# A change to a kernel

A Trainium2 kernel in Tile. Each change is traced through the code before it is run; then its result is given, and at the end why.

## The inputs

From the reference program:

~~~python
D_MODEL = 1024
BATCH = 1
SEQ = 512
DEPTH = 1
GRID_W = 64
CTX_LEN = 256
N_MIXERS = 2
N_A_LAYERS = (DEPTH + N_MIXERS - 1) // N_MIXERS
N_B_LAYERS = DEPTH // N_MIXERS
POOL_WINDOWS = (2, 4, 8, 16)
POOL_GROUPS = 4
POOL_GROUP_DIM = D_MODEL // POOL_GROUPS
NA_HEADS = 16
NA_HEAD_DIM = D_MODEL // NA_HEADS
WIN_H = 8
WIN_W = 16
COL_BAND = 2 * WIN_W
D_FF = 2816
CONV_W = 3
ADA_CHUNKS = 6
EPS = 1e-6
NEG_INF = -1e30
DEPTH_2 = 2
CHUNK = 64
Q_BLOCK = 128
N_HEADS = 16
HEAD_DIM = 64
D_ATT = N_HEADS * HEAD_DIM
SSM_GROUP = 16
D_SSM = D_MODEL
N_GROUPS = D_SSM // SSM_GROUP
STATE = 64
_FF_RAW = -(-8 * D_MODEL // 3)
D_FF_2 = -(-_FF_RAW // 256) * 256
N_FOX = (DEPTH_2 + 1) // 2
N_S5 = DEPTH_2 // 2
DT_MIN = 1e-3
DT_MAX = 1e-1
_drawn_inputs = setup_inputs
def setup_inputs(seed=0):
    out = dict(first_inputs(seed))
    for name, value in second_inputs(seed + 1).items():
        if name != "x":
            out[name + "_2"] = value
    return out
def setup_inputs(seed=0):
    import zlib
    import numpy as np
    out = dict(_drawn_inputs(seed))
    spreads = {}
    factors = {'ffn_conv_b': 3.846,
     'fox_q_gain_2': 4.061,
     'fox_k_gain_2': 4.102,
     's5_lam_re_2': 200.0,
     'mix_post_gain_2': 2.757,
     'ffn_post_gain_2': 3.717,
     's5_log_dt_2': 37.28,
     's5_lam_im_2': 34.456,
     's5_b_re_2': 48.048,
     's5_b_im_2': 48.224,
     's5_c_re_2': 48.864,
     's5_c_im_2': 48.12}
    for name, (base, spread) in spreads.items():
        noise = np.random.default_rng([zlib.crc32(name.encode()), seed]).standard_normal(out[name].shape)
        drawn = base * np.exp(spread * noise) if base else spread * noise
        out[name] = jnp.asarray(drawn.astype(out[name].dtype))
    for name, factor in factors.items():
        out[name] = (out[name] * factor).astype(out[name].dtype)
    return out
~~~

## The kernel

This version passes the check below. Parts that the changes do not touch are left out, as marked.

~~~python
from contextlib import ExitStack
import numpy as np
import concourse.bass as bass
import concourse.tile as tile
from concourse import mybir
from concourse._compat import with_exitstack
F32 = mybir.dt.float32
F32R = mybir.dt.float32r
I32 = mybir.dt.int32
AF = mybir.ActivationFunctionType
ALU = mybir.AluOpType
PSUM = bass.MemoryType.PSUM
S = 512
D = 1024
KD = 8
# ... lines 16 to 18 left out
NW = 8
RAW = 3
NSLOT = 51
HALF = 256
# ... lines 23 to 31 left out
class Weights:
    def __init__(self, k, units):
        self.k, self.units = k, units
        self.nd = self.np = self.ng = self.freed = 0
        self.raw, self.ready = [], []
        self.limit = len(units)
    def dma(self):
        while self.nd < min(len(self.units), self.limit) and self.nd - self.np < RAW:
            ap = self.units[self.nd]
            t = self.k.wp.tile([128, 1024], F32, name="raw", tag="raw", bufs=RAW)
            t = t[:, :ap.shape[1]]
            self.k.nc.sync.dma_start(t, ap)
            self.raw.append(t)
            self.nd += 1
    def prep(self):
# ... lines 47 to 50 left out
        hi = self.k.wp.tile([128, 1024], F32R, name="whi", tag="whi", bufs=NW)[:, :n]
        lo = self.k.wp.tile([128, 1024], F32R, name="wlo", tag="wlo", bufs=NW)[:, :n]
        nc.scalar.activation(hi, t, AF.Copy)
        nc.vector.tensor_tensor(lo, t, hi.bitcast(F32), op=ALU.subtract)
# ... lines 55 to 57 left out
    def fill(self):
        while self.np < min(len(self.units), self.limit, self.freed + NW):
            self.prep()
    def get(self):
        assert self.ready, "weights not ready"
        self.ng += 1
        return self.ready.pop(0)
# ... lines 65 to 68 left out
class Kern:
    def __init__(self, ctx, tc, a):
        self.tc, self.nc, self.a, self.ctx = tc, tc.nc, a, ctx
        nc = self.nc
        self.cp = ctx.enter_context(tc.tile_pool(name="cp", bufs=1))
        self.wp = ctx.enter_context(tc.tile_pool(name="wp", bufs=1))
        self.xp = ctx.enter_context(tc.tile_pool(name="xp", bufs=1))
        self.pp = ctx.enter_context(tc.tile_pool(name="pp", bufs=8, space=PSUM))
        self.sp = None
        self.dram = ctx.enter_context(tc.tile_pool(name="dr", bufs=1, space=bass.MemoryType.DRAM))
        self.bg = []
    def ps(self, name="ps"):
        return self.pp.tile([128, 512], F32, name=name, tag="ps", bufs=8)
    def s(self, name="s", dt=F32):
        return self.sp.tile([128, 512], dt, name=name, tag="s")
    def small(self, shape, name, dt=F32, bufs=2):
        return self.cp.tile(shape, dt, name=name, tag=name, bufs=bufs)
    def col(self, name, i):
        if name == "g2p":
            return self.g2p[:, i:i + 1]
        o, w = _COLS[name]
        assert i < w
        return self.cols[:, o + i:o + i + 1]
    def cslice(self, name):
        o, w = _COLS[name]
        return self.cols[:, o:o + w]
# ... lines 95 to 99 left out
    def split(self, src, hi, lo):
        self.nc.scalar.activation(hi, src, AF.Copy)
        self.nc.vector.tensor_tensor(lo, src, hi.bitcast(F32), op=ALU.subtract)
    def consts(self):
# ... lines 104 to 108 left out
        self.ones = self.cp.tile([128, 2], F32, name="ones")
# ... lines 110 to 116 left out
    def sums(self, ps, ssq, tts):
        for t in tts:
            self.nc.tensor.matmul(ps[:, t:t + 1], ssq[:, t * 128:(t + 1) * 128], self.ones[:, 0:1],
                                  start=True, stop=True)
    def rsqrt(self, src, n, out, mean, eps):
# ... lines 122 to 126 left out
        ts, tt, stt = nc.vector.tensor_scalar, nc.vector.tensor_tensor, nc.vector.scalar_tensor_tensor
# ... lines 128 to 148 left out
    def boundary(self, fin, post, pre, nxt):
# ... lines 150 to 153 left out
        ssq = self.s("ssq")
        H = (slice(0, HALF), slice(HALF, S))
        def evac(m, h, ps):
            c = slice(0, S) if h is None else H[h]
            pc = slice(0, S) if h is None else slice(0, HALF)
# ... lines 159 to 171 left out
        last = list(range(KD - sk, KD))
# ... lines 173 to 177 left out
        sps = self.ps("sums")
        bps = self.ps("bc")
# ... lines 180 to 200 left out
        ssq2 = self.s("ssq2")
        if nxt is not None:
            nxt.begin()
            uh = [self.s("uh", F32R) for _ in range(KD)]
            ul = [self.s("ul", F32R) for _ in range(KD)]
# ... lines 206 to 274 left out
    def rs_bc(self, rs):
# ... lines 276 to 278 left out
        self.nc.scalar.activation(t, p, AF.Copy)
        return t
class FFN:
# ... lines 282 to 285 left out
    def begin(self):
        k = self.k
        self.gu = [k.w.get() for _ in range(4)]
        self.gp = [k.ps("grp") for _ in range(4)]
    def group(self, kk, h):
        c = slice(0, S) if h is None else (slice(0, HALF), slice(HALF, S))[h]
        uh, ul = self.u
        for (wh, wl), p in zip(self.gu, self.gp):
            w = slice(kk * 128, (kk + 1) * 128)
            self.k.mm3(p[:, c], wh[:, w], wl[:, w], uh[kk][:, c], ul[kk][:, c], kk == 0, kk == KD - 1)
    def up(self, wu, p):
        uh, ul = self.u
        for kk in range(KD):
            w = slice(kk * 128, (kk + 1) * 128)
            self.k.mm3(p, wu[0][:, w], wu[1][:, w], uh[kk], ul[kk], kk == 0, kk == KD - 1)
    def evac(self, m, pg, pv, quick):
        k, nc = self.k, self.k.nc
        h = k.s("h")
        if self.conv:
            acc = []
            for j, p in ((0, pg), (22, pv)):
                t = k.s("cv")
                nc.scalar.activation(t, p, AF.Identity, bias=k.col("conv_b", j + m),
                                     scale=k.col("conv_w", 44 + j + m))
                nc.vector.scalar_tensor_tensor(t[:, 1:S], p[:, 0:S - 1], k.col("conv_w", j + m), t[:, 1:S],
                                               op0=ALU.mult, op1=ALU.add)
                nc.vector.scalar_tensor_tensor(t[:, 0:S - 1], p[:, 1:S], k.col("conv_w", 88 + j + m),
                                               t[:, 0:S - 1], op0=ALU.mult, op1=ALU.add)
                acc.append(t)
            g = k.s("gl")
            nc.scalar.activation(g, acc[0], AF.Gelu_apprx_tanh)
            v = acc[1]
        else:
# ... lines 319 to 321 left out
            nc.scalar.activation(g, t, AF.Silu)
# ... lines 323 to 326 left out
        k.split(h, hh, hl)
        self.h.append((hh, hl))
    def dthunk(self, w, p, j, c, n):
        def f():
            hh, hl = self.h[j]
            ws = slice(j * 128, (j + 1) * 128)
            self.k.mm3(p, w[0][:, ws], w[1][:, ws], hh[:, c], hl[:, c], j == 0, j == n - 1)
        return f
    def run(self):
# ... lines 336 to 338 left out
        for part, n in enumerate(PARTS):
# ... lines 340 to 346 left out
            for i, m in enumerate(ms):
                pg, pv = k.ps("pg"), k.ps("pv")
                self.up(k.w.get(), pg)
                self.up(k.w.get(), pv)
                if part == 0 and i == 0 and not self.conv:
                    self.rsb = k.rs_bc(self.rs)
                pend.append((m, pg, pv))
# ... lines 354 to 360 left out
            y = [k.s("yp") for _ in range(KD)] if part == 0 else self.y
            def yev(mm, p):
                if part == 0:
                    nc.scalar.activation(y[mm], p, AF.Copy)
# ... lines 365 to 367 left out
            w0, w1 = k.w.get(), k.w.get()
            p0, p1 = k.ps("py"), k.ps("py")
            c = slice(0, S)
# ... lines 371 to 376 left out
            for mm in range(2, KD):
                w = k.w.get()
                p = k.ps("py")
                for j in range(n):
                    self.dthunk(w, p, j, c, n)()
                yev(mm, p)
            self.y = y
        self.skew = 4
        self.fw = {}
    def thunks(self, m, h, p):
        k = self.k
        if m not in self.fw:
            self.fw[m] = k.w.get()
        n = PARTS[-1]
        c = slice(0, S) if h is None else (slice(0, HALF), slice(HALF, S))[h]
        pc = slice(0, S) if h is None else slice(0, HALF)
        return [self.dthunk(self.fw[m], p[:, pc], j, c, n) for j in range(n)]
    def retire(self, m):
        if m < KD - self.skew:
            self.k.w.retire(1)
        elif m == KD - 1:
            self.k.w.retire(self.skew)
    def fin(self):
        return Fin(self)
class Fin:
    def __init__(self, f):
        self.f, self.skew, self.y = f, f.skew, f.y
    def psum(self, m):
        return self.f.k.ps()
    def thunks(self, m, h, p):
        return self.f.thunks(m, h, p)
    def retire(self, m):
        self.f.retire(m)
    def evac(self, y, c, ps, pc):
        self.f.k.nc.vector.tensor_tensor(y[:, c], y[:, c], ps[:, pc], op=ALU.add)
# ... lines 412 to 656 stand in the diff
        self.skew, self.y = 4, None
        self.w, self.p, self.done = {}, {}, {}
    def psum(self, m):
        if m not in self.p:
            self.p[m] = self.k.ps("po")
        return self.p[m]
    def mv(self, t, h):
        if not self.perm:
            return t if h is None else t[:, h * HALF:(h + 1) * HALF]
        if h is None:
            return t
        return t.rearrange("p (t j) -> p t j", t=8)[:, :, h * 32:(h + 1) * 32]
    def thunks(self, m, h, p, n=KD):
        if m not in self.w:
            self.w[m] = self.k.w.get()
        wh, wl = self.w[m]
        out = p if h is None else p[:, 0:HALF]
        def f(kk):
            ws = slice(kk * 128, (kk + 1) * 128)
            zh, zl = self.z[kk]
            self.k.mm3(out, wh[:, ws], wl[:, ws], self.mv(zh, h), self.mv(zl, h), kk == 0, kk == KD - 1)
        n0 = self.done.get(m, 0) if h is None else 0
        r = [lambda kk=kk: f(kk) for kk in range(n0, n)]
        if h is None:
            self.done[m] = n
        return r
    def retire(self, m):
        if m < KD - self.skew:
            self.k.w.retire(1)
        elif m == KD - 1:
            self.k.w.retire(self.skew)
    def evac(self, y, c, ps, pc):
        if self.perm:
            nj = (pc.stop - pc.start) // 8
            o = y[:, c].rearrange("p (j t) -> p j t", t=8)
            i = ps[:, pc].rearrange("p (t j) -> p j t", j=nj)
            self.k.nc.scalar.activation(o, i, AF.Copy)
        else:
            self.k.nc.scalar.activation(y[:, c], ps[:, pc], AF.Copy)
class Fox:
# ... lines 697 to 699 left out
    def begin(self):
        k = self.k
        self.gu = [k.w.get() for _ in range(4)]
        self.gp = [k.ps("grp") for _ in range(4)]
    def group(self, kk, h):
        uh, ul = self.u
        mm = self.k.nc.tensor.matmul
        for t in ((0, 1), (2, 3))[h] if h is not None else range(4):
            tc = slice(t * 128, (t + 1) * 128)
            for c in range(2):
                wh, wl = self.gu[2 * c + kk // 4]
                ws = slice((kk % 4) * 256, (kk % 4 + 1) * 256)
                out = self.gp[t][:, c * 256:(c + 1) * 256]
                first, last = kk == 0, kk == KD - 1
                mm(out, uh[kk][:, tc], wh[:, ws], start=first and c == 0, stop=False, skip_group_check=True)
                mm(out, uh[kk][:, tc], wl[:, ws], start=False, stop=False, skip_group_check=True)
                mm(out, ul[kk][:, tc], wh[:, ws], start=False, stop=last, skip_group_check=True)
# ... lines 717 to 722 left out
    def tok(self, us, t, out, n=256):
        uh, ul = self.u
        tc = slice(t * 128, (t + 1) * 128)
        for kk in range(KD):
            rh, rl = self.wslice(us, kk, n)
            self.k.mm3(out, uh[kk][:, tc], ul[kk][:, tc], rh, rl, kk == 0, kk == KD - 1)
    def chunk(self, nu, ev, n=256):
        st = {}
        def f(t):
            k = self.k
            if t == 0:
                st["u"] = [k.w.get() for _ in range(nu)]
            if n > 256:
                p = k.ps("pc")
                self.tok(st["u"], t, p[:, 0:n], n)
                ev(t, p)
            else:
                if t % 2 == 0:
                    st["p"] = k.ps("pc")
# ... lines 742 to 749 left out
    def qk_ev(self, pr):
        k, nc = self.k, self.k.nc
        def ev(t, p):
            if t == 0:
                self.qr[pr] = [k.s("qr") for _ in range(2)]
            o = self.qr[pr][t // 2][:, (t % 2) * 256:(t % 2 + 1) * 256]
            nc.scalar.activation(o, p, AF.Copy, scale=self.rs[:, t:t + 1])
# ... lines 757 to 759 left out
    def qk_norm(self, pr):
        k, nc = self.k, self.k.nc
        ss = k.small([128, 16], "qss", bufs=2)
        r = k.small([128, 16], "qrn", bufs=2)
# ... lines 764 to 771 left out
        for i in range(2):
            v = qr[i].rearrange("p (a d) -> p a d", d=64)
            nc.vector.tensor_tensor(v, v, r[:, 8 * i:8 * i + 8, None].to_broadcast([128, 8, 64]), op=ALU.mult)
    def qk_tr(self, pr):
        k, nc = self.k, self.k.nc
        qr = self.qr.pop(pr)
        out = []
        for j in range(2):
# ... lines 780 to 783 left out
            hi, lo = k.s("qkh", F32R), k.s("qkl", F32R)
            g = (self.qg8 if j == 0 else k.col("kg", 0))
            nc.scalar.activation(hi, p, AF.Copy, scale=g)
            nc.vector.scalar_tensor_tensor(lo, p, g, hi.bitcast(F32), op0=ALU.mult, op1=ALU.subtract)
            out += [hi, lo]
# ... lines 789 to 810 left out
        nc.scalar.activation(e, e, AF.Exp, scale=-1.0)
        nc.scalar.activation(l, e, AF.Ln, bias=k.ones[0:16, 0:1])
        nc.vector.tensor_tensor(z, z, l, op=ALU.subtract)
        on = k.s("fo")[0:16, :]
        nc.gpsimd.memset(on, 1.0)
        c = k.s("fc")[0:16, :]
        nc.vector.tensor_tensor_scan(c, on, z, 0.0, op0=ALU.mult, op1=ALU.add)
        nc.scalar.activation(e, c, AF.Copy, scale=-1.0)
# ... lines 819 to 825 left out
    SEG = ((0, 0, 128), (0, 128, 384), (1, 0, 384), (2, 0, 512))
# ... lines 827 to 840 left out
        self.bias[h] = b3
    def sc(self, h):
# ... lines 843 to 859 left out
        bias = self.bias.pop(h)
        for b in range(4):
# ... lines 862 to 864 left out
            nc.vector.tensor_tensor_reduce(out=s3[i][:, c0:c1], in0=p3[i][:, o:o + n], in1=bias[i][:, c0:c1],
                                           op0=ALU.add, op1=ALU.max, scale=1.0, scalar=-3.0e38,
                                           accum_out=mx[:, b:b + 1])
            nc.vector.tensor_scalar(nm[:, b:b + 1], mx[:, b:b + 1], -1.0, None, op0=ALU.mult)
            nc.scalar.activation(s3[i][:, c0:c1], s3[i][:, c0:c1], AF.Exp, bias=nm[:, b:b + 1],
                                 accum_out=rsum[:, b:b + 1])
# ... lines 871 to 876 left out
    def tr(self, h):
        k, nc = self.k, self.k.nc
        s3 = self.p.pop(h)
        ps = [k.ps("ptr") for _ in range(3)]
        pt = [k.s("pT") for _ in range(3)]
        for j in range(4):
            i, o = ((0, 0), (1, 0), (2, 0), (1, 384))[j]
            for b in range(j, 4):
                si, c0, _ = self.SEG[b]
# ... lines 886 to 929 left out
    def og_tr(self, g):
        k, nc = self.k, self.k.nc
        og = self.og.pop(g)
        for f in range(2):
# ... lines 934 to 937 left out
            hi, lo = k.s("ogh", F32R), k.s("ogl", F32R)
# ... lines 939 to 942 left out
        self.qr, self.qkT, self.v, self.ck, self.bias = {}, {}, {}, {}, {}
# ... lines 944 to 1014 left out
class S5Prep:
# ... lines 1016 to 1022 left out
        self.first = [self.init0, self.init1, self.init2]
        self.todo = [lambda i=i: self.piece(i) for i in range(18)]
        self.st, self.bc = {}, {}
# ... lines 1026 to 1079 left out
        nc.scalar.activation(sn, sn, AF.Sin, scale=-1.0, bias=self.hpi)
# ... lines 1081 to 1087 left out
    def init2(self):
        k, nc = self.k, self.k.nc
        tt = nc.vector.tensor_tensor
# ... lines 1091 to 1095 left out
        tt(t[1], lre, lre, op=ALU.mult)
        tt(t[2], lim, lim, op=ALU.mult)
        tt(t[1], t[1], t[2], op=ALU.add)
        nc.vector.reciprocal(t[1], t[1])
        tt(t[2], nre, lre, op=ALU.mult)
        tt(t[3], aim, lim, op=ALU.mult)
        tt(t[2], t[2], t[3], op=ALU.add)
        tt(self.zr, t[2], t[1], op=ALU.mult)
        tt(t[2], aim, lre, op=ALU.mult)
        tt(t[3], nre, lim, op=ALU.mult)
        tt(t[2], t[2], t[3], op=ALU.subtract)
        tt(self.zi, t[2], t[1], op=ALU.mult)
    def elem(self, i):
# ... lines 1109 to 1115 left out
        ar, ai = wc[:, 0:256], wc[:, 256:512]
        bc = self.bc.pop(i)
# ... lines 1118 to 1141 left out
        g(q(ar), bb(br), n8(0), op=ALU.mult)
        g(q(t4), bb(bi), n8(1), op=ALU.mult)
        g(ar, ar, t4, op=ALU.subtract)
# ... lines 1145 to 1155 left out
    def mats(self, i):
# ... lines 1157 to 1162 left out
        for h in range(2):
            hr = slice(64 * h, 64 * h + 64)
            for ri, c in ((0, cr), (1, ci)):
                src = c[hr].rearrange("p (r x) -> p r x", r=2)[:, :, 16:144]
# ... lines 1167 to 1175 left out
        ks = k.s("s5ks")[0:16, :].rearrange("p (r h x) -> p r h x", r=2, h=2)
# ... lines 1177 to 1184 left out
        ks = ks.rearrange("p r h x -> p (r h) x")
# ... lines 1186 to 1191 left out
class S5:
# ... lines 1193 to 1232 left out
    def sv(self, m):
# ... lines 1234 to 1247 left out
        tt, gt = nc.vector.tensor_tensor, nc.gpsimd.tensor_tensor
        ar, ai, br, bi = a[:, 0:256], a[:, 256:512], b[:, 0:256], b[:, 256:512]
        tt(ar, vr, c, op=ALU.mult)
        tt(br, vi, s, op=ALU.mult)
        tt(ai, vi, c, op=ALU.mult)
        tt(bi, vr, s, op=ALU.mult)
        tt(ar, ar, br, op=ALU.add)
        tt(ai, ai, bi, op=ALU.subtract)
        nc.vector.tensor_tensor_scan(br, d0, ar, 0.0, op0=ALU.mult, op1=ALU.add)
# ... lines 1257 to 1263 left out
        gt(ar, br, c, op=ALU.mult)
        gt(ai, br, s, op=ALU.mult)
        tt(w1, bi, s, op=ALU.mult)
        tt(w2, bi, c, op=ALU.mult)
# ... lines 1268 to 1294 left out
    def gelu(self, m):
# ... lines 1296 to 1298 left out
        hi, lo = k.s("yh", F32R), k.s("yl", F32R)
# ... lines 1300 to 1303 left out
        for kk in ks:
# ... lines 1305 to 1307 left out
    def glu_ev(self, m, p):
# ... lines 1309 to 1312 left out
        nc.scalar.activation(t, p, AF.Tanh, scale=0.5)
        nc.vector.scalar_tensor_tensor(t, t, 1.0, y, op0=ALU.add, op1=ALU.mult)
        hi, lo = k.s("zh", F32R), k.s("zl", F32R)
        nc.scalar.activation(hi, t, AF.Copy, scale=0.5)
        nc.vector.scalar_tensor_tensor(lo, t, 0.5, hi.bitcast(F32), op0=ALU.mult, op1=ALU.subtract)
# ... lines 1318 to 1384 left out
def ffn_units(up, down):
    u = []
    m = 0
    for p, n in enumerate(PARTS):
        for _ in range(n):
            u += [up[m, 0], up[m, 1]]
            m += 1
        for yy in range(KD):
            u.append(down[p][yy])
    return u
def prestart(k, nxt, pre):
    nc = k.nc
    nxt.begin()
    uh = [k.s("uh", F32R) for _ in range(KD)]
    ul = [k.s("ul", F32R) for _ in range(KD)]
    nxt.u = (uh, ul)
    ssq = k.s("ssq2")
    for i in range(KD):
        g = k.col(*pre(i))
        nc.scalar.activation(uh[i], k.x[i], AF.Copy, scale=g)
        nc.vector.scalar_tensor_tensor(ul[i], k.x[i], g, uh[i].bitcast(F32), op0=ALU.mult, op1=ALU.subtract)
        if i == 0:
            nc.scalar.activation(ssq, k.x[i], AF.Square)
        else:
            q = k.s("sq")
            nc.scalar.activation(q, k.x[i], AF.Square)
            nc.gpsimd.tensor_tensor(ssq, ssq, q, op=ALU.add)
        nxt.group(i, None)
    sp2 = k.ps("sums2")
    k.sums(sp2, ssq, (0, 1, 2, 3))
    nxt.rs = k.small([128, 4], "rs")
# ... lines 1416 to 1418 left out
def body(ctx, tc, a, phases):
    k = Kern(ctx, tc, a)
    units = []
    for ph in phases:
        if ph == "p1":
            units += [a["pool"][i] for i in range(2)]
            units += ffn_units(a["f1_up"], [a["f1_d%d" % p] for p in range(len(PARTS))])
        if ph == "m0":
            units += list_units(a["fox_qk"], 8, 2)[:4] + [a["fox_v0"][:, :816], a["fox_v0"][:, 816:1632],
                                                           a["fox_v0"][:, 1632:]]
            for kind, i in (("q", 2), ("q", 3), ("v", 1), ("q", 4), ("q", 5), ("g", 0), ("v", 2), ("q", 6),
# ... lines 1430 to 1432 left out
                units += [t[i][:, 0:1024], t[i][:, 1024:2048]]
            units += [a["fox_out"][m] for m in range(8)]
        if ph == "m1":
            for nm in ("s5_win", "s5_glu", "s5_wout"):
                units += [a[nm][m] for m in range(8)]
        if ph in ("w0", "w1"):
            i = int(ph[1])
            units += ffn_units(a["sw_up"][i], [a["sw_d%d" % p][i] for p in range(len(PARTS))])
    k.w = Weights(k, units)
    with tc.manual_schedule():
        k.consts()
        k.load_x()
        k.sp = ctx.enter_context(tc.tile_pool(name="sp", bufs=NSLOT))
        if "m1" in phases:
            k.prep = S5Prep(k)
            if "w0" not in phases:
                for f in k.prep.first + k.prep.todo:
                    f()
            elif "p1" not in phases:
                k.bg += k.prep.first
        objs = [make(k, ph) for ph in phases]
        if phases[0] == "p1":
            Start(k).run(objs[0])
            if "m1" in phases:
                k.bg += k.prep.first
        else:
            k.w.fill()
            prestart(k, objs[0], objs[0].pre)
        for o, nx, ph in zip(objs, objs[1:] + [None], phases):
            if ph == "w0" and "m1" in phases:
                k.bg += k.prep.todo
            o.run()
            while k.bg:
                k.step()
            k.boundary(o.fin(), o.post, nx and nx.pre, nx)
def list_units(t, n, parts):
    r = []
    for i in range(n):
        w = t[i].shape[1] // parts
        r += [t[i][:, j * w:(j + 1) * w] for j in range(parts)]
    return r
def make(k, ph):
    i = int(ph[1])
    if ph == "p1":
        o = FFN(k, True)
        o.post = lambda j: ("g2p", j)
# ... lines 1479 to 1485 left out
def cols_array(ins):
    v = np.zeros((128, NCOLS), np.float32)
    def put(name, arr, off=0):
        o, w = _COLS[name]
        arr = np.asarray(arr).reshape(-1, 128).T
        v[:, o + off:o + off + arr.shape[1]] = arr
    put("c", ins["c"])
    put("ada_b", ins["ada_b"])
    for n, s in (("mix_pre", "mix_pre_g"), ("mix_post", "mix_post_g"), ("ffn_pre", "ffn_pre_g"),
                 ("ffn_post", "ffn_post_g"), ("pool_scale", "pool_scale"), ("conv_w", "ffn_conv_w"),
                 ("conv_b", "ffn_conv_b"), ("pre2", "mix_pre_gain_2"), ("post2", "mix_post_gain_2"),
                 ("fpre2", "ffn_pre_gain_2"), ("fpost2", "ffn_post_gain_2")):
        put(n, ins[s])
    put("qg", np.concatenate([np.asarray(ins["fox_q_gain_2"]).ravel()] * 2))
    put("kg", np.concatenate([np.asarray(ins["fox_k_gain_2"]).ravel()] * 2))
    return v
def up_units(g, u):
    r = [np.asarray(w).reshape(8, 128, 22, 128).transpose(2, 1, 0, 3).reshape(22, 128, 1024) for w in (g, u)]
    return np.ascontiguousarray(np.stack(r, 1))
def down_units(w):
    out = []
    h0 = 0
    for n in PARTS:
        b = np.asarray(w)[h0 * 128:(h0 + n) * 128].reshape(n, 128, 8, 128).transpose(2, 1, 0, 3)
        out.append(np.ascontiguousarray(b.reshape(8, 128, n * 128)))
        h0 += n
    return out
def ssm_order():
    return np.arange(128).reshape(8, 16).T.ravel()
def tok_units(w):
    w = np.asarray(w)
    return w.reshape(8, 128, w.shape[1]).transpose(1, 0, 2).reshape(128, -1)
def sq_units(w):
# ... lines 1519 to 1525 stand in the diff
    e = np.zeros((4, 16), np.float32)
# ... lines 1527 to 1533 stand in the diff
        f["f1_d%d" % p] = d
    w = np.asarray(ins["fox_w_in_2"])[0]
    f["fox_qk"] = np.stack([tok_units(np.concatenate([w[:, i * 128:(i + 1) * 128],
                                                      w[:, 1024 + i * 128:1024 + (i + 1) * 128]], 1)) for i in range(8)])
    f["fox_v0"] = tok_units(np.concatenate([w[:, 2048:2304], w[:, 4096:4112]], 1))
    f["fox_v"] = np.stack([tok_units(w[:, 2048 + i * 256:2048 + (i + 1) * 256]) for i in range(1, 4)])
    f["fox_g"] = np.stack([tok_units(w[:, 3072 + i * 256:3072 + (i + 1) * 256]) for i in range(4)])
    f["fox_out"] = sq_units(np.asarray(ins["fox_w_out_2"])[0])
    i8 = lambda n: np.asarray(ins[n])[0]
    cpt = lambda v: v.reshape(32, 2, 64).transpose(1, 2, 0).reshape(128, 32)
    f["s5_par"] = np.ascontiguousarray(np.concatenate(
        [cpt(i8("s5_lam_re_2")), cpt(i8("s5_lam_im_2")),
         cpt(np.broadcast_to(i8("s5_log_dt_2")[:, None], (64, 64)))], 1))
    b4 = [i8(n).reshape(32, 2, 64, 16).transpose(1, 2, 0, 3).reshape(128, 32, 16) for n in ("s5_b_re_2", "s5_b_im_2")]
    c4 = [i8(n).transpose(0, 2, 1).reshape(32, 2, 64, 16).transpose(1, 2, 0, 3).reshape(128, 32, 16)
          for n in ("s5_c_re_2", "s5_c_im_2")]
    f["s5_bc"] = np.ascontiguousarray(np.stack(b4 + c4, 1).reshape(128, 4, 16, 32).transpose(2, 0, 1, 3).reshape(16, 128, 128))
    f["s5_d"] = np.ascontiguousarray(i8("s5_d_2").reshape(64, 16).T)
    row = np.concatenate([np.arange(1, 65), np.arange(9), [0.0], np.ones(63)]).astype(np.float32)
    f["s5_cst"] = np.ascontiguousarray(np.broadcast_to(row, (128, 137)))
    for n, w in (("s5_win", "s5_w_in_2"), ("s5_glu", "s5_w_glu_2"), ("s5_wout", "s5_w_out_2")):
        o = (np.arange(8)[:, None] * 128 + ssm_order()[None]).ravel()
        m = i8(w)
        if n != "s5_wout":
            m = m[:, o]
        if n != "s5_win":
            m = m[o]
        f[n] = sq_units(m)
    f["bf"] = np.ascontiguousarray(np.asarray(ins["fox_b_f_2"]).reshape(16, 1))
    f["x"] = np.ascontiguousarray(np.asarray(ins["x"])[0].T.reshape(8, 128, 512).transpose(1, 0, 2))
    f["cols"] = cols_array(ins)
    f["ident"] = np.eye(128, dtype=np.float32)
    f["sw_up"] = np.stack([up_units(ins["ffn_w_gate_2"][i], ins["ffn_w_up_2"][i]) for i in range(2)])
    d = [down_units(ins["ffn_w_down_2"][i]) for i in range(2)]
# ... lines 1568 to 1570 left out
def kernel(**inputs):
# ... lines 1572 to 1584 left out
    return np.ascontiguousarray(y.transpose(1, 0, 2).reshape(1024, 512).T)[None]
~~~

## The check

Each version is built for the chip and then run in the instruction-level simulator with its race detector on. The run must end, and the outputs must be finite and agree with the reference within bounds. A version can fail by a data race, a semaphore race, a deadlock, NaN or inf, wrong values, a read of memory that it has not written, or a refusal by the build. The simulator fills memory that was never written with NaN and refuses most reads of bytes that still belong to an earlier tile. Tile gives a tile its slot at its first write; tiles of one tag take their slots in the order in which the code first writes them, while other ready work may be reordered; a deadlock over slots is found when the kernel is built. The race detector takes semaphore waits and drains, with what follows from them, as order. Queue order serves between TensorE's matmuls and transposes, except in the row-tile case below; on another engine it does not order a compute instruction's write after an earlier compute instruction's read, whatever the distance. It also counts as data races, when nothing orders them, two engines on one PSUM bank and 32-partition quadrant, reads included; two matmuls from different row tiles of one tiling mode into one bank and quadrant; and two Pool instructions in which different Q7 cores both read or both write the same 16 partitions, the cores being counted from each operand's start partition. A wait on an engine's compute instruction covers its earlier compute instructions. Most reads of SBUF or PSUM bytes last written under another tensor's name are refused, padding included.

## Change 1, to the kernel above

~~~diff
--- before.py
+++ after.py
@@ -412,245 +412,279 @@
 class Start:
     def __init__(self, k):
         self.k = k
-    def more(self, n):
+    def issue(self, n):
         k = self.k
-        for j, kk in self.queue[:n]:
-            t = [k.s("ada") for _ in range(2)]
-            for i in range(2):
-                k.nc.sync.dma_start(t[i], k.a["ada"][j, kk][:, i * 512:(i + 1) * 512])
-            self.pc[j, kk] = t
+        for j, i, pe in self.queue[:n]:
+            if pe:
+                t = k.wp.tile([128, 1024], F32, name="adap", tag="raw", bufs=RAW)
+            else:
+                t = k.wp.tile([128, 1024], F32, name="adad", tag="wlo", bufs=NW)
+            k.nc.sync.dma_start(t, k.a["ada_p" if pe else "ada_d"][j, i])
+            self.pc[j, i, pe] = t
         self.queue = self.queue[n:]
-    def ada_dve(self, j, kk, first):
+    def dots(self, t, col):
+        for i in range(2):
+            self.k.nc.vector.tensor_tensor_reduce(out=t[i], in0=t[i], in1=self.csb[i], op0=ALU.mult, op1=ALU.add,
+                                                  scale=1.0, scalar=0.0, accum_out=self.dc[:, i, col:col + 1])
+    def dve(self, j, i):
+        t = self.pc.pop((j, i, False))
+        self.dots([t[:, 0:512], t[:, 512:1024]], j * 8 + 4 + i)
+    def pe(self, j, i):
+        k, nc = self.k, self.k.nc
+        if i == 0:
+            self.row[j] = k.ps("ar")
+        t = self.pc.pop((j, i, True))
+        for h in range(2):
+            kk = 2 * i + h
+            nc.tensor.matmul(self.row[j][0:1, :], self.cs[:, kk:kk + 1], t[:, h * 512:(h + 1) * 512],
+                             start=kk == 0, stop=kk == 7)
+        if i == 3:
+            r = k.s("arow")
+            nc.scalar.activation(r[0:1, :], self.row.pop(j)[0:1, :], AF.Copy)
+            self.arow[j] = r
+    def pcols(self, j):
+        k, nc = self.k, self.k.nc
+        p = k.ps("ac")
+        r = self.arow.pop(j)
+        for i in range(4):
+            nc.tensor.matmul(p[:, i:i + 1], r[0:1, i * 128:(i + 1) * 128], k.ones[0:1, 0:1], start=True, stop=True)
+        c = slice(j * 8, j * 8 + 4)
+        nc.vector.tensor_tensor(self.mods[:, c], p[:, 0:4], k.cslice("ada_b")[:, c], op=ALU.add)
+    def dcols(self, j, n):
         nc = self.k.nc
-        t = self.pc[j, kk]
-        if first:
-            self.acc[j] = [self.k.s("acc") for _ in range(2)]
-        for a, w in zip(self.acc[j], t):
-            if first:
-                nc.vector.tensor_scalar(a, w, self.cs[:, kk:kk + 1], None, op0=ALU.mult)
-            else:
-                nc.vector.scalar_tensor_tensor(a, w, self.cs[:, kk:kk + 1], a, op0=ALU.mult, op1=ALU.add)
-        self.more(1)
-    def ada_pe(self, j, ks):
-        k, nc = self.k, self.k.nc
-        p = [k.ps("ar") for _ in range(2)]
-        for kk in ks:
-            for i in range(2):
-                nc.tensor.matmul(p[i][0:1, :], self.cs[:, kk:kk + 1], self.pc[j, kk][i],
-                                 start=kk == ks[0], stop=kk == ks[-1])
-            self.more(1)
-        r = [k.s("arow") for _ in range(2)]
-        for i in range(2):
-            nc.scalar.activation(r[i][0:1, :], p[i][0:1, :], AF.Copy)
-        self.row[j] = r
-    def ada_cols(self, j, last=None):
-        k, nc = self.k, self.k.nc
-        p = k.ps("ac")
-        srcs = []
-        if j in self.acc:
-            srcs.append((self.acc.pop(j), 128, self.k.ones[:, 0:1]))
-        if j in self.row:
-            srcs.append((self.row.pop(j), 1, self.k.ones[0:1, 0:1]))
-        if last is not None:
-            srcs.append((self.pc[j, last], 128, self.cs[:, last:last + 1]))
-        for n, (t, kr, o) in enumerate(srcs):
-            for i in range(8):
-                nc.tensor.matmul(p[:, i:i + 1], t[i // 4][0:kr, i % 4 * 128:(i % 4 + 1) * 128], o, start=(n == 0 and i == 0),
-                                 stop=n == len(srcs) - 1, skip_group_check=True)
-        nc.vector.tensor_tensor(self.mods[:, j * 8:(j + 1) * 8], p[:, 0:8], k.cslice("ada_b")[:, j * 8:(j + 1) * 8],
-                                op=ALU.add)
+        c = slice(j * 8 + 8 - n, j * 8 + 8)
+        nc.vector.tensor_tensor(self.mods[:, c], self.dc[:, 0, c], self.dc[:, 1, c], op=ALU.add)
+        nc.vector.tensor_tensor(self.mods[:, c], self.mods[:, c], self.k.cslice("ada_b")[:, c], op=ALU.add)
     def mod(self, j):
         return self.mods[:, j * 8:(j + 1) * 8]
-    def sumsq(self, tiles, adds):
-        k, nc = self.k, self.k.nc
-        ssq = k.s("ssq")
-        nc.scalar.activation(ssq, tiles[0], AF.Square)
-        for t in tiles[1:]:
-            q = k.s("sq")
-            nc.scalar.activation(q, t, AF.Square)
-            adds(ssq, ssq, q, op=ALU.add)
-        return ssq
-    def norm(self, ssq):
-        k = self.k
+    def norm(self, parts):
+        k, nc = self.k, self.k.nc
         sp = k.ps("sums")
-        k.sums(sp, ssq, range(4))
+        for t in range(4):
+            for i, q in enumerate(parts):
+                nc.tensor.matmul(sp[:, t:t + 1], q[:, t * 128:(t + 1) * 128], k.ones[:, 0:1],
+                                 start=i == 0, stop=i == len(parts) - 1)
         r = k.small([128, 4], "rs")
         for g in k.rsqrt(sp[:, 0:4], 4, r, 1.0 / D, EPS):
             g()
         p = k.ps("bc")
         k.bcast(p, r, range(4))
         return p
-    def mix(self, i):
+    def square(self, i, src):
+        k, nc = self.k, self.k.nc
+        q = k.s("sq")
+        nc.scalar.activation(q, src, AF.Square)
+        if i in (0, 1, 7):
+            self.sq.append(q)
+        elif i % 2 == 0:
+            nc.gpsimd.tensor_tensor(self.sq[0], self.sq[0], q, op=ALU.add)
+        else:
+            nc.vector.tensor_tensor(self.sq[1], self.sq[1], q, op=ALU.add)
+    def window(self, i, eng):
         k, nc = self.k, self.k.nc
         g = i // 2
         w = 2 << g
-        tt = nc.gpsimd.tensor_tensor if i in (4, 6) else nc.vector.tensor_tensor
-        u = self.u[i]
-        sc = k.wp.tile([128, 1024], F32, name="win", tag="whi", bufs=NW)
-        a = sc[:, 0:512 + 16]
-        b = k.wp.tile([128, 1024], F32, name="win2", tag="whi", bufs=NW)[:, 0:528] if w > 2 else None
-        lo, hi = 1, 527
-        if w > 2:
+        tt = eng.tensor_tensor
+        u = self.xr[i]
+        out = k.s("win")
+        e = w // 2
+        ec = self.edge[:, 16 * g:16 * g + 16]
+        if w == 2:
+            tt(out[:, 1:512], u[:, 0:511], u[:, 1:512], op=ALU.add)
+            tt(out[:, 0:1], u[:, 0:1], ec[:, 0:1], op=ALU.mult)
+        else:
+            a = k.wp.tile([128, 1024], F32, name="win", tag="whi", bufs=NW)[:, 0:528]
+            b = k.wp.tile([128, 1024], F32, name="win2", tag="whi", bufs=NW)[:, 0:528] if w > 4 else None
+            lo, hi = 1, 527
             nc.gpsimd.memset(a[:, 0:8], 0.0)
             nc.gpsimd.memset(a[:, 521:528], 0.0)
-        tt(a[:, 9:520], u[:, 0:511], u[:, 1:512], op=ALU.add)
-        nc.gpsimd.tensor_copy(a[:, 8:9], u[:, 0:1])
-        if w > 2:
+            nc.gpsimd.tensor_copy(a[:, 8:9], u[:, 0:1])
             nc.gpsimd.tensor_copy(a[:, 520:521], u[:, 511:512])
-        d = 1
-        while 2 * d < w:
-            lo, hi = lo + d, hi - d
-            tt(b[:, lo:hi], a[:, lo - d:hi - d], a[:, lo + d:hi + d], op=ALU.add)
-            a, b = b, a
-            d *= 2
-        e = w // 2
-        ec = self.edge[:, 16 * g:16 * g + 16]
-        nc.vector.tensor_tensor(a[:, 8:8 + e], a[:, 8:8 + e], ec[:, 0:e], op=ALU.mult)
-        nc.vector.tensor_tensor(a[:, 520 - e:520], a[:, 520 - e:520], ec[:, 16 - e:16], op=ALU.mult)
-        z = k.s("z")
-        nc.vector.scalar_tensor_tensor(z, a[:, 8:520], 1.0 / w, u, op0=ALU.mult, op1=ALU.subtract)
-        hi_, lo_ = k.s("zh", F32R), k.s("zl", F32R)
-        k.split(z, hi_, lo_)
-        self.z[i] = (hi_, lo_)
+            tt(a[:, 9:520], u[:, 0:511], u[:, 1:512], op=ALU.add)
+            d = 1
+            while 4 * d < w:
+                lo, hi = lo + d, hi - d
+                tt(b[:, lo:hi], a[:, lo - d:hi - d], a[:, lo + d:hi + d], op=ALU.add)
+                a, b = b, a
+                d *= 2
+            tt(out, a[:, 8 - d:520 - d], a[:, 8 + d:520 + d], op=ALU.add)
+            tt(out[:, 0:e], out[:, 0:e], ec[:, 0:e], op=ALU.mult)
+            tt(out[:, 512 - e:512], out[:, 512 - e:512], ec[:, 16 - e:16], op=ALU.mult)
+        self.win[i] = out
     def run(self, nxt):
         k, nc = self.k, self.k.nc
-        self.pc, self.acc, self.row, self.z = {}, {}, {}, {}
+        self.pc, self.row, self.arow, self.win = {}, {}, {}, {}
         self.mods = k.cp.tile([128, 48], F32, name="mods")
+        self.dc = k.cp.tile([128, 2, 48], F32, name="dc")
         self.cs = k.cp.tile([128, 8], F32, name="cs")
-        self.edge = k.cp.tile([128, 64], F32, name="edge")
+        self.edge = k.cp.tile([128, 72], F32, name="edge")
+        self.csb = [k.s("csb") for _ in range(2)]
+        for i in range(2):
+            nc.sync.dma_start(self.csb[i], k.a["c_row"][0:1, i * 512:(i + 1) * 512].to_broadcast([128, 512]))
         nc.sync.dma_start(self.edge, k.a["edge"])
+        order = (1, 0, 2, 4, 3)
+        self.queue = [(j, i, pe) for j in order for i in range(4) for pe in (True, False)]
+        x = k.x
+        self.issue(6)
         nc.scalar.activation(self.cs, k.cslice("c"), AF.Silu)
-        order = (1, 0, 2, 4, 3)
-        self.queue = [(j, kk) for j in order for kk in range(8)]
-        self.more(7)
+        self.sq = []
+        for i in range(KD):
+            self.square(i, x[i])
+            if i == 5:
+                for h in range(2):
+                    nc.scalar.activation(self.csb[h], self.csb[h], AF.Silu)
+        def pe(j, i):
+            self.pe(j, i)
+            self.issue(2)
+        pe(1, 0)
+        bc = self.norm(self.sq)
+        bcs = k.s("bcs")
+        nc.scalar.activation(bcs, bc, AF.Copy)
+        pe(1, 1)
+        xr = self.xr = [k.s("xr") for i in range(KD)]
+        for i in (6, 4):
+            nc.gpsimd.tensor_tensor(xr[i], x[i], bcs, op=ALU.mult)
+            self.window(i, nc.gpsimd)
+        for i in (0, 1):
+            nc.vector.tensor_tensor(xr[i], x[i], bc, op=ALU.mult)
+            self.dve(1, i)
+        for i in (0, 1):
+            self.window(i, nc.vector)
+        pe(1, 2)
+        pe(1, 3)
+        for i in (2, 3, 5, 7):
+            nc.vector.tensor_tensor(xr[i], x[i], bc, op=ALU.mult)
+        self.dve(1, 2)
+        self.dve(1, 3)
+        pe(0, 0)
+        self.pcols(1)
+        self.dcols(1, 4)
+        for i in (2, 3):
+            self.window(i, nc.vector)
+        pe(0, 1)
+        self.dve(0, 0)
+        self.window(5, nc.vector)
+        pe(0, 2)
+        self.dve(0, 1)
+        self.window(7, nc.vector)
+        self.dve(0, 2)
+        pe(0, 3)
+        gm = k.small([128, 8], "gm", bufs=1)
+        ngm = k.small([128, 8], "ngm", bufs=1)
+        nsh = k.small([128, 8], "nsh", bufs=1)
+        nc.vector.scalar_tensor_tensor(gm, self.mod(1), 1.0, k.cslice("mix_pre"), op0=ALU.add, op1=ALU.mult)
+        nc.vector.tensor_scalar(ngm, gm, -1.0, None, op0=ALU.mult)
+        nc.vector.tensor_tensor(gm, gm, self.edge[:, 64:72], op=ALU.mult)
+        self.dve(0, 3)
+        self.pcols(0)
+        self.dcols(0, 4)
+        sh = self.mod(0)
+        nc.vector.tensor_scalar(nsh, sh, -1.0, None, op0=ALU.mult)
+        pe(2, 0)
+        pe(2, 1)
         k.w.limit = 2
-        k.w.dma()
-        x = k.x
-        ssq = self.sumsq(x, nc.vector.tensor_tensor)
-        bc = self.norm(ssq)
-        xr = []
-        for i in range(KD):
-            t = k.s("xr")
-            nc.vector.tensor_tensor(t, x[i], bc, op=ALU.mult)
-            xr.append(t)
-        self.u = xr
-        for j in order[:2]:
-            for kk in range(5):
-                self.ada_dve(j, kk, kk == 0)
-            self.ada_pe(j, (5, 6, 7))
-            self.ada_cols(j)
-        gm = k.small([128, 8], "gm", bufs=1)
-        nc.vector.scalar_tensor_tensor(gm, self.mod(1), 1.0, k.cslice("mix_pre"), op0=ALU.add, op1=ALU.mult)
-        for i in (6, 4, 0, 1, 2, 3, 5, 7):
-            nc.scalar.activation(xr[i], xr[i], AF.Identity, scale=gm[:, i:i + 1],
-                                 bias=self.mods[:, i:i + 1])
-        k.w.fill()
-        wu = [k.w.get(), k.w.get()]
+        wu = []
         y = [None] * KD
-        ssq = k.s("ssq")
-        firsty = [True]
+        z = [None] * KD
+        self.sq = []
         def pool_mm(g):
             wh, wl = wu[g // 2]
             for mt in range(2):
                 p = k.ps("pp")
                 for kt in range(2):
                     o = (g % 2) * 512 + kt * 256 + mt * 128
-                    zh, zl = self.z[2 * g + kt]
+                    zh, zl = z[2 * g + kt]
                     k.mm3(p, wh[:, o:o + 128], wl[:, o:o + 128], zh, zl, kt == 0, kt == 1)
                 i = 2 * g + mt
                 y[i] = k.s("y")
-                nc.scalar.activation(y[i], p, AF.Copy, scale=k.col("pool_scale", i))
-                if firsty[0]:
-                    nc.scalar.activation(ssq, y[i], AF.Square)
-                    firsty[0] = False
+                if mt:
+                    nc.vector.tensor_scalar(y[i], p, k.col("pool_scale", i), None, op0=ALU.mult)
                 else:
-                    q = k.s("sq")
-                    nc.scalar.activation(q, y[i], AF.Square)
-                    nc.gpsimd.tensor_tensor(ssq, ssq, q, op=ALU.add)
-        self.mix(6)
-        self.mix(4)
-        self.mix(0)
-        self.mix(1)
-        pool_mm(0)
-        self.ada_pe(2, range(8))
-        self.mix(2)
-        self.mix(3)
-        pool_mm(1)
-        self.mix(5)
-        pool_mm(2)
-        self.mix(7)
-        pool_mm(3)
+                    nc.scalar.activation(y[i], p, AF.Copy, scale=k.col("pool_scale", i))
+                self.square(i, y[i])
+        def z1(i):
+            nc.scalar.activation(self.win[i], self.win[i], AF.Identity, scale=gm[:, i:i + 1], bias=sh[:, i:i + 1])
+            nc.vector.scalar_tensor_tensor(xr[i], xr[i], ngm[:, i:i + 1], self.win[i], op0=ALU.mult, op1=ALU.add)
+        def z2(i):
+            b = nsh[:, i:i + 1]
+            h, l = k.s("zh", F32R), k.s("zl", F32R)
+            nc.scalar.activation(h, xr[i], AF.Identity, bias=b)
+            nc.vector.scalar_tensor_tensor(l, xr[i], b, h.bitcast(F32), op0=ALU.add, op1=ALU.subtract)
+            z[i] = h, l
+        for i in range(KD + 1):
+            if i < KD:
+                z1(i)
+            if i:
+                z2(i - 1)
+            if i == 1:
+                k.w.fill()
+                wu = [k.w.get(), k.w.get()]
+            if i and i % 2 == 0:
+                pool_mm(i // 2 - 1)
+            if i in (2, 4):
+                pe(2, 2 + (i - 2) // 2)
+            if i == 6:
+                self.dve(2, 0)
+                self.dve(2, 1)
         k.w.retire(2)
-        self.ada_cols(2)
-        for kk in range(5):
-            self.ada_dve(4, kk, kk == 0)
-        bc = self.norm(ssq)
+        self.dve(2, 2)
+        self.dve(2, 3)
+        self.pcols(2)
+        self.dcols(2, 4)
         gp = k.small([128, 8], "gp", bufs=1)
         nc.vector.tensor_tensor(gp, self.mod(2), k.cslice("mix_post"), op=ALU.mult)
-        ssq2 = k.s("ssq2")
+        bc = self.norm(self.sq)
+        for i in range(4):
+            pe(4, i)
+        self.pcols(4)
+        for i in range(4):
+            self.dve(4, i)
+        self.dcols(4, 4)
+        gm2 = k.small([128, 8], "gm2", bufs=1)
+        nc.vector.scalar_tensor_tensor(gm2, self.mod(4), 1.0, k.cslice("ffn_pre"), op0=ALU.add, op1=ALU.mult)
+        self.sq = []
         for i in range(KD):
             t = k.s("xt")
             nc.vector.scalar_tensor_tensor(t, y[i], gp[:, i:i + 1], bc, op0=ALU.mult, op1=ALU.mult)
-            nc.vector.tensor_tensor(x[i], x[i], t, op=ALU.add)
-            if i == 0:
-                nc.scalar.activation(ssq2, x[i], AF.Square)
-            else:
-                q = k.s("sq")
-                nc.scalar.activation(q, x[i], AF.Square)
-                nc.gpsimd.tensor_tensor(ssq2, ssq2, q, op=ALU.add)
-        self.ada_pe(4, (5, 6, 7))
-        self.ada_cols(4)
-        bc = self.norm(ssq2)
-        xr = []
-        for i in range(KD):
-            t = k.s("xr")
-            nc.vector.tensor_tensor(t, x[i], bc, op=ALU.mult)
-            xr.append(t)
-        gm2 = k.small([128, 8], "gm2", bufs=1)
-        nc.vector.scalar_tensor_tensor(gm2, self.mod(4), 1.0, k.cslice("ffn_pre"), op0=ALU.add, op1=ALU.mult)
-        for kk in range(4):
-            self.ada_dve(3, kk, kk == 0)
-        self.ada_pe(3, (4, 5, 6))
+            (nc.gpsimd if i % 2 else nc.vector).tensor_tensor(x[i], x[i], t, op=ALU.add)
+            self.square(i, x[i])
+        for i in range(4):
+            pe(3, i)
         k.w.limit = len(k.w.units)
         k.w.fill()
-        self.ada_cols(3, 7)
+        for i in range(4):
+            self.dve(3, i)
+        bc = self.norm(self.sq)
+        self.pcols(3)
+        self.dcols(3, 4)
+        sh2 = self.mod(3)
         nxt.begin()
         uh = [k.s("uh", F32R) for _ in range(KD)]
         ul = [k.s("ul", F32R) for _ in range(KD)]
         nxt.u = (uh, ul)
+        def u1(i):
+            nc.vector.scalar_tensor_tensor(xr[i], x[i], gm2[:, i:i + 1], bc, op0=ALU.mult, op1=ALU.mult)
+        u1(0)
         for i in range(KD):
-            u = xr[i]
-            nc.scalar.activation(u, xr[i], AF.Identity, scale=gm2[:, i:i + 1], bias=self.mod(3)[:, i:i + 1])
-            k.split(u, uh[i], ul[i])
+            b = sh2[:, i:i + 1]
+            nc.scalar.activation(uh[i], xr[i], AF.Identity, bias=b)
+            if i + 1 < KD:
+                u1(i + 1)
+            nc.vector.scalar_tensor_tensor(ul[i], xr[i], b, uh[i].bitcast(F32), op0=ALU.add, op1=ALU.subtract)
             nxt.group(i, None)
-        self.a5 = None
-        k.bg += [lambda kk=kk: self.late(kk) for kk in range(10)]
+        k.bg += [lambda kk=kk: self.late(kk) for kk in range(9)]
         k.g2p = k.cp.tile([128, 8], F32, name="g2p")
     def late(self, n):
         k, nc = self.k, self.k.nc
-        if n == 0:
-            self.a5 = [k.s("acc5") for _ in range(2)]
-        if n == 9:
-            return self.late_cols()
         if n:
-            kk = n - 1
-            for t, a in zip(self.pc.pop((5, kk)), self.a5):
-                if kk == 0:
-                    nc.vector.tensor_scalar(a, t, self.cs[:, kk:kk + 1], None, op0=ALU.mult)
-                else:
-                    nc.vector.scalar_tensor_tensor(a, t, self.cs[:, kk:kk + 1], a, op0=ALU.mult, op1=ALU.add)
+            self.dots(self.pc.pop(n - 1), 40 + n - 1)
         if n < 8:
-            self.pc[5, n] = [k.s("ada5") for _ in range(2)]
+            self.pc[n] = [k.s("ada5") for _ in range(2)]
             for i in range(2):
-                nc.sync.dma_start(self.pc[5, n][i], k.a["ada"][5, n][:, i * 512:(i + 1) * 512])
-    def late_cols(self):
-        k, nc = self.k, self.k.nc
-        p = k.ps("ac")
-        for i in range(8):
-            nc.tensor.matmul(p[:, i:i + 1], self.a5[i // 4][:, (i % 4) * 128:(i % 4 + 1) * 128], k.ones[:, 0:1],
-                             start=True, stop=True)
-        nc.vector.tensor_tensor(self.mod(5), p[:, 0:8], k.cslice("ada_b")[:, 40:48], op=ALU.add)
-        nc.vector.tensor_tensor(k.g2p, self.mod(5), k.cslice("ffn_post"), op=ALU.mult)
+                nc.sync.dma_start(self.pc[n][i], k.a["ada_l"][n][:, i * 512:(i + 1) * 512])
+        if n == 8:
+            self.dcols(5, 8)
+            nc.vector.tensor_tensor(k.g2p, self.mod(5), k.cslice("ffn_post"), op=ALU.mult)
 class OutProj:
     def __init__(self, k, z, perm):
         self.k, self.z, self.perm = k, z, perm
@@ -1519,7 +1553,12 @@
     return np.ascontiguousarray(np.asarray(w).reshape(8, 128, 8, 128).transpose(2, 1, 0, 3).reshape(8, 128, 1024))
 def host_arrays(ins):
     f = {}
-    f["ada"] = np.ascontiguousarray(np.asarray(ins["ada_w"])[0].reshape(8, 128, 6, 1024).transpose(2, 0, 1, 3))
+    w = np.asarray(ins["ada_w"])[0].reshape(1024, 6, 1024)[:, :5]
+    f["ada_p"] = np.ascontiguousarray(w[:, :, :512].reshape(4, 2, 128, 5, 512).transpose(3, 0, 2, 1, 4)
+                                      .reshape(5, 4, 128, 1024))
+    f["ada_d"] = np.ascontiguousarray(w[:, :, 512:].transpose(1, 2, 0).reshape(5, 4, 128, 1024))
+    f["ada_l"] = np.ascontiguousarray(np.asarray(ins["ada_w"])[0][:, 5120:].T.reshape(8, 128, 1024))
+    f["c_row"] = np.ascontiguousarray(np.asarray(ins["c"]).reshape(1, 1024))
     f["pool"] = np.ascontiguousarray(np.asarray(ins["pool_w"])[0].reshape(2, 2, 2, 128, 256)
                                      .transpose(0, 3, 1, 2, 4).reshape(2, 128, 1024))
     t = np.arange(S)
@@ -1527,7 +1566,8 @@
     for g, w in enumerate((2, 4, 8, 16)):
         r = w / (np.minimum(t + w // 2, S) - np.maximum(t - w // 2, 0)).astype(np.float32)
         e[g, :8], e[g, 8:] = r[:8], r[-8:]
-    f["edge"] = np.ascontiguousarray(np.broadcast_to(e.reshape(1, 64), (128, 64)))
+    e = np.concatenate([e.ravel(), np.repeat(1.0 / np.array([2, 4, 8, 16], np.float32), 2)]).reshape(1, 72)
+    f["edge"] = np.ascontiguousarray(np.broadcast_to(e, (128, 72)))
     w = np.asarray(ins["ffn_w_up"])[0]
     f["f1_up"] = up_units(w[:, :FF], w[:, FF:])
     for p, d in enumerate(down_units(np.asarray(ins["ffn_w_down"])[0])):
~~~

### Trace

**Step 1. The diff, in order.**
- `more` becomes `issue`. PE pieces take wp tag `raw` (3 slots) and DVE pieces take wp tag `wlo` (8 slots), both [128,1024].
- `ada_dve`, `ada_pe` and `ada_cols` become `dots`, `dve`, `pe`, `pcols` and `dcols`. They use `dc` [128,2,48], `csb`, PSUM `ar` and `ac`, and `arow`.
- `sumsq` and `norm` now use three partial square tiles.
- `mix` becomes `window`, which works on unscaled `xr`. `z1` and `z2` follow it.
- `edge` grows to 72 columns.
- `run` is reordered. `k.w.dma()` goes, and `k.w.fill()` moves into the z loop.
- The second norm and the u computation are fused, and `late` uses `dots`.
- Host arrays `ada_p`, `ada_d`, `ada_l`, `c_row` and a wider `edge` replace `ada`.

**Step 2. Host layouts.** `ada_p` is reshaped (4,2,128,5,512) and transposed to (5,4,128,2,512), so piece i holds K blocks 2i and 2i+1. `kk = 2 * i + h` matches this. `ada_d` is (5,512,1024) cut into 4x128 output rows, and column `j * 8 + 4 + i` matches. `ada_l` gives columns 40..47. `dc[:, 0, c]` plus `dc[:, 1, c]` closes the sum over 1024.

**Step 3. Window.** For w=4, d stays 1 and `out` = a[7:519]+a[9:521], which covers taps t-2..t+1. For w=8, b[2:526] is built, then b[6:518]+b[10:522] is taken. For w=16 the last range is 4..524, and a[4:516]+a[12:524] stays inside it. The bytes of `a` are covered by 0:8, 8:9, 9:520, 520:521 and 521:528. For w=2, `out[:, 0:1]` and `out[:, 1:512]` fill the tile. No unwritten read is found.

**Step 4. Algebra of z.** The old z was avg(gm·x+sh) − (gm·x+sh). The new one forms gm/w·win + sh, adds −gm·x, then adds −sh. `ngm` is computed before `gm` is multiplied by `edge[:, 64:72]`, so it keeps the full gm. The values agree.

**Step 5. Operands.** `tensor_tensor` on GpSimd reads `bcs`, an SBUF copy, not `bc` in PSUM. The Trainium skill (PSUM page) says GpSimd cannot touch PSUM, so the copy is needed and present. `x[i] + t` on Pool is SBUF only. Each VectorE op has at most one PSUM tensor. In `norm` each column's group ends before the next column starts.

**Step 6. `raw` slots, first trips.** `issue(6)` takes the first six queue entries: PE pieces (1,0), (1,1), (1,2) and three DVE pieces. All 3 `raw` slots are now full. Each `pe` consumes one piece and then calls `issue(2)`, which writes one new PE piece. After n calls 3+n are issued and n are consumed, so 3 are always held until the queue runs dry.

**Step 7. `raw` slots at the first fill.** Before the z loop the calls are four for j=1, four for j=0 and `pe(2, 0)`, `pe(2, 1)`, so n=10. Thirteen pieces are issued, and (2,2), (2,3), (4,0) hold all three slots. At i==1 comes `k.w.fill()`. The old early `k.w.dma()` is gone, so the first pool unit's `raw` tile is the fourteenth of the tag. `Weights.dma` checks `self.nd - self.np < RAW`, which counts weights and not `adap` tiles. Its `dma_start` must therefore wait for the slot of (2,2), whose reader is `pe(2, 2)`.

**Step 8. Can `pe(2, 2)` come first?** At i==2 the code writes `pool_mm(i // 2 - 1)` and then `pe(2, 2 + (i - 2) // 2)`. `pool_mm(0)` reads `wh, wl = wu[0]`, made by `prep` from the fourteenth tile. Keeping TensorE in code order gives a ring: weight DMA waits on `pe(2,2)`, which waits on `pool_mm(0)`, which waits on `prep`, which waits on the weight DMA. The second unit likewise needs (2,3), read only at i==4. The body of `prep` before the split is left out, but its source is a `raw` tile in any case.

**Step 9. What could dissolve the ring.** `pe(2,2)` needs only `cs`, its loaded piece and the open `ar` bank. A scheduler free to pull ready work forward could run it first. The code is under `tc.manual_schedule()`, and `Weights` gates its work by `freed` and `nd - np`, which is how code kept in written order is balanced. That points to no reordering across `pool_mm(0)`, though it is not shown.

**Step 10. `wlo` slots at the last fill.** Before it, `retire(2)` has run and np is 2. If freed is 2, eight preps follow, each writing one `wlo` tile. DVE pieces (3,0)..(3,3) still hold four of the eight slots, because `self.dve(3, i)` stands after `k.w.fill()`. The fifth `nc.vector.tensor_tensor(lo, ...)` waits for `dve(3, 0)`, a later instruction on the same VectorE. This is a second ring of the same kind. The PE pieces are all consumed there, so `raw` is clear.

**Step 11. `wlo` in the pool phase.** At the first fill 13 DVE pieces are issued and 8 consumed, so 5+2 fit in 8. `pe(2,3)` makes it nine, and that load waits for `dve(2, 0)` at i==6. `dve(2, 0)` depends on nothing behind that load, so no ring forms here.

**Step 12. `s` and PSUM.** In the pool phase at most 8 `xr`, 8 `win`, 16 z and 8 y overlap partly, plus a handful, under 51. `ar` for j=2 stays open across `pool_mm`, with seven banks left. `late` keeps two `csb` tiles where two `acc5` stood.

**Step 13. Weighing.** Arithmetic and layouts hold. The first thing met is the `raw` ring at the first `k.w.fill()`, followed by the `wlo` ring at the last fill. Both are certain if engine order follows the code, and both vanish only if ready work is pulled past the blocked instruction. A slot deadlock found by the build is the forecast, with real doubt over that freedom.

Verdict before the run: it deadlocks (chance of passing: 37 in 100).

### Result

The version deadlocked.

~~~text
DeadlockException: Deadlock detected!
Tile raw_393 (needed by I-394, InstDMACopy from kernel.py::43) is waiting for a slot of tag 'raw' (without tag= or offset=, a tile's tag is its name) of pool 'wp' (bufs=3); all of that tag's slots are held by adap_351, adap_375, adap_381.
If the tiles on a line above must be live at the same time, raise bufs= for their tag or give some of them another tag.
  line 1621, in kernel: with tile.TileContext(nc) as tc:
~~~

## Trying a fix

Steps 7 and 8 found it: `raw_393`, a weight tile written by I-394, needs a slot while `adap_351`, `adap_375` and `adap_381`, pieces (2,2), (2,3) and (4,0), hold all three. Here the weight pieces get `raw` to themselves. Step 10's `wlo` ring at the last fill is mended too.

~~~diff
--- before.py
+++ after.py
@@ -417,5 +417,5 @@
         for j, i, pe in self.queue[:n]:
             if pe:
-                t = k.wp.tile([128, 1024], F32, name="adap", tag="raw", bufs=RAW)
+                t = k.wp.tile([128, 1024], F32, name="adap", tag="whi", bufs=NW)
             else:
                 t = k.wp.tile([128, 1024], F32, name="adad", tag="wlo", bufs=NW)
@@ -651,8 +651,8 @@
         for i in range(4):
             pe(3, i)
+        for i in range(4):
+            self.dve(3, i)
         k.w.limit = len(k.w.units)
         k.w.fill()
-        for i in range(4):
-            self.dve(3, i)
         bc = self.norm(self.sq)
         self.pcols(3)
~~~

In `whi` three pieces meet at most two window tiles or two weights, five of eight slots, and none is live at the last fill. In `wlo` the peak is eight: seven pieces and the second unit at `pe(2, 3)`, after `pool_mm(1)` ends the first. The last fill then finds all eight free. No space is added. Left-out lines of `prep` and `retire`, and values never yet run, remain the risk. Chance of passing: 77 in 100.

The patched version passed the check.

The pass confirms that the build finds slots and the values agree; it ran on no chip. The patch cures the fault: `raw` now serves weights alone, and the window work stays. PE pieces now share `whi` with windows and weights, and the last fill follows `dve(3, i)`. No run tested that move alone. The counts hold by the printed lines, with `prep` and `retire` left out.

## Why change 1 failed

The rule comes from the stated slot rule and the message: a tile gets its slot at its first write, and the tiles of a tag are served in code order. A slot must therefore come free through a reader that does not itself wait, by data or by the order of its engine, for the requested tile. Here the first slot to come free is that of (2,2), and its reader `pe(2, 2)` stands on TensorE behind `pool_mm(0)`, which needs the weight tile that is waiting. In the earlier kernel the ada tiles came from `k.s("ada")`, outside `raw`, so the count in `Weights.dma` covered the whole tag.

On a chip. The build stops while the instructions are being ordered, so no program exists and nothing reaches a chip.

The trace in hindsight. The forecast was right. Steps 6 to 8 decided it. Two side claims, neither deciding, do not hold. Step 11 counts nine at `pe(2,3)` and has that load wait for `dve(2, 0)`. It need not, because the last reader of the `wlo` tile of `wu[0]` is `pool_mm(1)`, written just before `pe(2,3)`, so the count stays at eight. Step 8 says the second unit needs the slot of (2,3), but it could likely also take the first unit's slot once `prep` has read that tile. Step 9 left reordering open; the result settles that the scheduler did not escape the ring. Step 10 rested on the left-out `retire` body for freed being 2. Its `wlo` ring, eight preps against four free slots, was never seen in a run; the patched version lacks it, since `dve(3, i)` now stands before the last `k.w.fill()`. Step 8 relied on `prep` reading a `raw` tile, its first lines being left out.

To carry over. When new tiles are put under a tag that another object meters with its own counter, count both kinds together at each request, and check that the reader freeing the slot does not wait, by data or by the order of its engine, for something that needs the requested tile.
